# A change to a kernel

A Trainium2 kernel in Tile. Each change is traced through the code before it is run; then its result is given, and at the end why.

## The inputs

From the reference program:

~~~python
D_MODEL = 1024
BATCH = 1
SEQ = 256
DEPTH = 1
GRID_W = 64
CTX_LEN = 256
HEAD_DIM = 64
N_HEADS = 16
N_KV_HEADS = 4
GROUP = N_HEADS // N_KV_HEADS
ATTN_W = N_HEADS * HEAD_DIM
KV_W = N_KV_HEADS * HEAD_DIM
WINDOW = 128
ATTN_BLOCK = 128
ATTN_SCALE = HEAD_DIM ** -0.5
ROPE_BASE = 10000.0
ROPE_PAIRS = HEAD_DIM // 4
POOL_WINDOWS = (2, 4, 8, 16)
N_POOL_GROUPS = len(POOL_WINDOWS)
POOL_W = D_MODEL
POOL_GROUP_W = POOL_W // N_POOL_GROUPS
IN_W = ATTN_W + 2 * KV_W + POOL_W + 2 * D_MODEL
SPLIT_POINTS = (ATTN_W, ATTN_W + KV_W, ATTN_W + 2 * KV_W,
                ATTN_W + 2 * KV_W + POOL_W, ATTN_W + 2 * KV_W + POOL_W + D_MODEL)
N_EXPERTS = 32
TOP_K = 4
D_FF = D_MODEL
SWIGLU_ALPHA = 1.702
SWIGLU_LIMIT = 7.0
EXPERT_BLOCK = 128
NORM_EPS = 1e-5
NEG_INF = -1e30
EPS = 1e-6
ROPE_THETA = 10000.0
NSA_HEADS = 8
NSA_KV_GROUPS = 2
NSA_GROUP = NSA_HEADS // NSA_KV_GROUPS
NSA_WIDTH = NSA_HEADS * HEAD_DIM
KV_WIDTH = NSA_KV_GROUPS * HEAD_DIM
CMP_BLOCK = 32
def setup_inputs(seed=0):
    out = dict(first_inputs(seed))
    for name, value in second_inputs(seed + 1).items():
        if name != "x":
            out[name + "_2"] = value
    for name, value in third_inputs(seed + 2).items():
        if name != "x":
            out[name + "_3"] = value
    return out
def setup_inputs(seed=0):
    import zlib
    import numpy as np
    out = dict(_drawn_inputs(seed))
    spreads = {}
    factors = {'attn_sink': 8.0}
    for name, (base, spread) in spreads.items():
        noise = np.random.default_rng([zlib.crc32(name.encode()), seed]).standard_normal(out[name].shape)
        drawn = base * np.exp(spread * noise) if base else spread * noise
        out[name] = jnp.asarray(drawn.astype(out[name].dtype))
    for name, factor in factors.items():
        out[name] = (out[name] * factor).astype(out[name].dtype)
    return out
~~~

## The kernel

This version passes the check below. Parts that the changes do not touch are left out, as marked.

~~~python
from itertools import chain
import numpy as np
import concourse.bass as bass
from concourse import mybir
from concourse.bass import ds
F32 = mybir.dt.float32
F32R = mybir.dt.float32r
U32 = mybir.dt.uint32
I32 = mybir.dt.int32
AF = mybir.ActivationFunctionType
ALU = mybir.AluOpType
AX = mybir.AxisListType
PSUM = bass.MemoryType.PSUM
P = 128
NEG = -1e30
MOE_RING = 8
T = 256
D = 1024
class Ctx:
    pass
def bcast_rows(ap1d, n=P):
    return ap1d.unsqueeze(0).broadcast_to([n, ap1d.shape[-1]])
def in_turn(*gens, rounds=None):
    live = list(gens)
    while live and rounds != 0:
        rounds = rounds and rounds - 1
        for g in list(live):
            for _ in range(g[1]):
                if next(g[0], live) is live:
                    live.remove(g)
                    break
def step(gen, n):
    for _ in range(n):
        next(gen, None)
def body(tc, A, out, stages=("b1", "moe", "b2", "peer", "b3"), dbg=None):
    nc = tc.nc
    dbg = dbg or {}
    uid = [0]
    def nm(s):
        uid[0] += 1
        return f"{s}_{uid[0]}"
    class Pool:
        def __init__(self, name, bufs=1, nb=None, **k):
            self.nb = nb or {}
            if k.get("space") is None:
                k["reuse_waits"] = "tile"
            self.cm = tc.tile_pool(name=name, bufs=bufs, **k)
        def __enter__(self):
            self.p = self.cm.__enter__()
            return self
        def __exit__(self, *a):
            return self.cm.__exit__(*a)
        def __call__(self, tag, shape, dt=F32, bufs=None):
            bufs = self.nb.get(tag, bufs)
            kw = {} if bufs is None else {"bufs": bufs}
            return self.p.tile(list(shape), dt, tag=tag, name=nm(tag), **kw)
    mm = nc.tensor.matmul
    with Pool("cst") as cst, Pool("ring", bufs=5) as ring, Pool("psum", nb={"ps": 4, "pd": 3, "pa": 1}, space=PSUM) as psp:
        def pst():
            return psp("ps", [P, 512])
        def psd():
            return psp("pd", [P, 512])
        def psa():
            return psp("pa", [P, 512])
        K = Ctx()
        K.ring = ring
        K.flip = 0
        K.pending = None
        K.ahead = {}
        K.waiting = []
        ident = cst("ident", [P, P])
        nc.sync.dma_start(ident, A["c_ident"])
        cols = cst("cols", [P, A["p_cols"].shape[1]])
        nc.sync.dma_start(cols, A["p_cols"])
        x = cst("x", [P, 2, D])
        nc.sync.dma_start(x, A["x"].rearrange("(a p) d -> p a d", p=P))
        mhalf = cst("mhalf", [P, 4])
        nc.vector.memset(mhalf, -0.5)
        ones = cst("ones", [P, P])
        nc.vector.memset(ones, 1.0)
        mods = {}
        def col(name):
            o, n = COLS[name]
            return cols[:, o : o + n]
        def load(src):
            sh = src.shape
            n = 1
            for s in sh[1:]:
                n *= s
            v = K.ring("w", [P, 2048])[0 : sh[0], 0:n]
            if len(sh) == 3:
                v = v.rearrange("p (k n) -> p k n", k=sh[1])
            elif len(sh) == 4:
                v = v.rearrange("p (a b n) -> p a b n", a=sh[1], b=sh[2])
            nc.sync.dma_start(v, src)
            return v
        def load8(src):
            return [load(src[:, 4 * h : 4 * h + 4, :]) for h in range(2)]
        def split(pool, raw, n, eng=None):
            h = pool("wh", [P, 1024], F32R)[:, 0:n]
            l = pool("wl", [P, 1024], F32R)[:, 0:n]
            nc.scalar.copy(h, raw)
            K.flip += 1
            eng = eng or (nc.gpsimd if K.flip % 4 == 0 else nc.vector)
            eng.tensor_tensor(l, raw, h.bitcast(F32), ALU.subtract)
            return h, l
        def dense_steps(pool, hTs, halves, n=512, k0=0, kt=8):
            ps = [(psd if i < 2 else pst)() for i in range(2 * len(hTs))]
            def at(kk):
                raw = halves[kk // 4]
                raw = raw[kk % 4 // 2] if isinstance(raw, list) else raw[:, kk % 4 : kk % 4 + 2, :]
                raw = raw.rearrange("p k n -> p (k n)")
                wh, wl = split(pool, raw, 2 * n)
                for i, (hh, hl) in enumerate(hTs):
                    for a in range(2):
                        o = ps[2 * i + a][:, 0:n]
                        for m, (h, w) in enumerate(((hh, wh), (hl, wh), (hh, wl))):
                            for k in range(2):
                                ins = mm(o, h[:, kk - k0 + k, a * P : (a + 1) * P], w[:, k * n : (k + 1) * n],
                                         start=(kk == k0 and m == 0 and k == 0), stop=(kk == k0 + kt - 2 and m == 2 and k == 1))
                later(ins)
            return ps, at
        def dense(pool, hTs, halves, n=512, k0=0, kt=8):
            ps, at = dense_steps(pool, hTs, halves, n, k0, kt)
            for kk in range(k0, k0 + kt, 2):
                at(kk)
            return ps
        def dense_T(pool, hT, halves, psd=psd):
            ps = [psd(), psd()]
            hh, hl = hT
            for kk in range(0, 8, 2):
                raw = halves[kk // 4][:, kk % 4 : kk % 4 + 2, :].rearrange("p k n -> p (k n)")
                wh, wl = split(pool, raw, 1024)
                for n2 in range(2):
                    for m, (h, w) in enumerate(((hh, wh), (hl, wh), (hh, wl))):
                        for k in range(2):
                            for n in range(2):
                                c = k * 512 + (2 * n2 + n) * P
                                mm(ps[n2][:, n * T : (n + 1) * T], w[:, c : c + P], h[:, kk + k, :],
                                   start=(kk == 0 and m == 0 and k == 0 and n == 0), stop=(kk == 6 and m == 2 and k == 1), skip_group_check=True)
            return ps
        def ada_start(pool, names):
            cpad = pool("cpad", [P, 8, 32])
            nc.gpsimd.memset(cpad, 0.0)
            for j, n in enumerate(names):
                c = col(n)
                t = pool("silu", [P, 8], bufs=2)
                nc.scalar.activation(t, c, AF.Tanh, scale=0.5)
                nc.vector.tensor_scalar(t, t, 0.5, 0.5, ALU.mult, ALU.add)
                nc.vector.tensor_tensor(cpad[:, :, j], t, c, ALU.mult)
            return cpad
        def ada(pool, cpad, wdram, chunks, mod, nvec, bname, psd=psd):
            for c in chunks:
                w = load8(wdram[c])
                ps = psd()
                for j in range(2):
                    for g in range(4):
                        k = 2 * g + j
                        mm(ps[32 * g : 32 * g + 32], cpad[:, k, :], w[k // 4][:, k % 4, :], start=(j == 0), stop=(j == 1), tile_position=(0, 32 * g))
                r = pool("b2", [P, 512])
                nc.scalar.copy(r, ps)
                pt = psd()
                for b in range(4):
                    nc.tensor.transpose(pt[:, b * P : (b + 1) * P], r[:, b * P : (b + 1) * P], ident)
                pv = pt.rearrange("p (b g v) -> p b g v", b=4, g=4)
                for v in range(nvec):
                    m = lambda t: t[:, 0:16].rearrange("p (s k) -> p s k", s=2)[:, :, 2 * c : 2 * c + 2]
                    d = m(mod[:, v, :])
                    nc.vector.tensor_reduce(d, pv[:, :, :, v].rearrange("p (s k) g -> p s k g", s=2), AX.X, ALU.add)
                    nc.vector.tensor_tensor(d, d, m(col(bname)), ALU.add)
        def silu(t, name):
            c = col(name)
            nc.scalar.activation(t, c, AF.Tanh, scale=0.5)
            nc.vector.tensor_scalar(t, t, 0.5, 0.5, ALU.mult, ALU.add)
            nc.vector.tensor_tensor(t, t, c, ALU.mult)
            return t
        def later(ins=None, turns=2):
            for e in list(K.waiting):
                e[1] += 1
                if ins is None:
                    e[0]()
                elif e[1] >= turns:
                    with K.tc.issue_after(ins.ins):
                        e[0]()
                else:
                    continue
                K.waiting.remove(e)
        def ada_group(pool, sv, src, g4, mod, bname, ws=(), tag="aacc", wtag=None):
            def reduced(acc, h):
                ps = psa()
                for c in range(2):
                    mm(ps[32 * c : 32 * c + 32], ones[:, 0:32], acc[:, c * 512 : (c + 1) * 512], start=True, stop=True, tile_position=(0, 32 * c))
                r = acc[0:64, 0:512]
                nc.scalar.copy(r, ps[0:64])
                pt = psa()
                for b in range(4):
                    nc.tensor.transpose(pt[:, b * 64 : (b + 1) * 64], r[:, b * P : (b + 1) * P], ident[0:64, 0:64])
                pv = pt[:, 0:256].rearrange("p (b c v) -> p c b v", b=4, c=2)
                m = lambda t: t[:, 16 * g4 + 8 * h : 16 * g4 + 8 * h + 8].rearrange("p (c b) -> p c b", c=2)
                nc.vector.tensor_tensor(m(mod[:, 0, :]), pv[:, :, :, 0], m(col(bname)), ALU.add)
            for i in range(8):
                h, k = i // 4, 2 * (i % 4)
                if i < len(ws):
                    w = [ws[i][:, 0, :], ws[i][:, 1, :]]
                elif wtag is None:
                    w = load(src[:, k : k + 2, h * 1024 : (h + 1) * 1024])
                    w = [w[:, 0, :], w[:, 1, :]]
                else:
                    w = [pool(wtag, [P, 1024]) for _ in range(2)]
                    for j in range(2):
                        nc.sync.dma_start(w[j], src[:, k + j, h * 1024 : (h + 1) * 1024])
                    yield
                if k == 0:
                    later()
                    acc = pool(tag, [P, 1024])
                t = w[0] if k else acc
                nc.scalar.activation(t, w[0], AF.Copy, scale=sv[:, k : k + 1])
                nc.vector.scalar_tensor_tensor(t, w[1], sv[:, k + 1 : k + 2], t, ALU.mult, ALU.add)
                if k:
                    (nc.vector if k == 6 else nc.gpsimd).tensor_tensor(acc, acc, t, ALU.add)
                if k == 6:
                    K.waiting.append([lambda acc=acc, h=h: reduced(acc, h), 0])
                if wtag is None:
                    yield
        def gate_rows(pool, tag, gcol, psd=psd, g=None):
            g = pool(tag, [P, D]) if g is None else g
            for h in range(2):
                ps = psd()
                for k in range(4):
                    d = pool("diag", [P, P], bufs=2)
                    nc.vector.tensor_scalar(d, ident, gcol[:, 4 * h + k : 4 * h + k + 1], None, ALU.mult)
                    mm(ps[:, k * P : (k + 1) * P], ones, d, start=True, stop=True)
                nc.scalar.copy(g[:, h * 512 : (h + 1) * 512], ps)
            return g
        def rms_stats(pool, src, n, eps, tag="rs"):
            m = len(src)
            r = pool(tag + "_r", [P, m], bufs=2)
            for i, s in enumerate(src):
                j = pool("b4", [P, n])
                v = pool(tag + "_v", [P, 2], bufs=3)
                if i % 2 == 0:
# ... lines 242 to 247 left out
        def scaled(pool, xt, eps, tag, xs=None):
            r = rms_stats(pool, [xt[:, 0, :], xt[:, 1, :]], D, eps)
            xs = pool(tag, [P, 2, D]) if xs is None else xs
            nc.vector.tensor_scalar(xs[:, 0, :], xt[:, 0, :], r[:, 0:1], None, ALU.mult)
            nc.scalar.activation(xs[:, 1, :], xt[:, 1, :], AF.Copy, scale=r[:, 1:2])
            return r, xs
        def normed(pool, eps, tag):
# ... lines 255 to 261 left out
            for a in range(2):
                j = pool("b4", [P, D])
                nc.scalar.activation(j, x[:, a, :], AF.Square, accum_out=v[:, a : a + 1])
                nc.vector.tensor_tensor(xg[:, a, :], x[:, a, :], gb, ALU.mult)
                j = pool("b4", [P, D])
                if a:
                    nc.scalar.activation(j, xg[:, a, :], AF.Square, accum_out=v[:, 2 + a : 3 + a])
# ... lines 269 to 275 left out
            def finish():
                with K.tc.issue_after(ins.ins):
                    nc.vector.tensor_scalar(v[:, 0:2], v[:, 0:2], 1.0 / D, eps1, ALU.mult, ALU.add)
                nc.gpsimd.tensor_tensor(v[:, 0:2], v[:, 0:2], mhalf[:, 0:2], ALU.pow)
                nc.vector.tensor_scalar(x[:, 0, :], xg[:, 0, :], v[:, 0:1], None, ALU.mult)
                nc.scalar.activation(x[:, 1, :], xg[:, 1, :], AF.Copy, scale=v[:, 1:2])
            return xs, finish
        def transposed(src, ks, use):
            for k2 in ks[::2]:
                pt = pst()
                for k in (k2, k2 + 1):
                    for a in range(2):
                        nc.tensor.transpose(pt[:, (k - k2) * T + a * P : (k - k2) * T + (a + 1) * P], src[:, a, k * P : (k + 1) * P], ident)
                use(k2, pt)
        def to_T(src, dst, nk=8, scale=1.0):
            def use(k, pt):
                d = dst[:, k : k + 2, :].rearrange("p k t -> p (k t)")
                if (k // 2) % 2 == 0:
                    nc.scalar.activation(d, pt, AF.Copy, scale=scale)
                else:
                    nc.vector.tensor_scalar(d, pt, scale, None, ALU.mult)
            transposed(src, range(nk), use)
        def mod_T(src, dst, gs):
            def use(k2, pt):
                for k in (k2, k2 + 1):
                    t = pt[:, (k - k2) * T : (k - k2 + 1) * T]
                    if k % 2 == 0:
                        nc.scalar.activation(dst[:, k, :], t, AF.Copy, scale=gs[:, k : k + 1])
                    else:
                        nc.vector.tensor_scalar(dst[:, k, :], t, gs[:, k : k + 1], None, ALU.mult)
            transposed(src, range(8), use)
# ... lines 307 to 330 left out
        def gmod(pool, tag, g, sc):
            t = pool(tag, [P, 8])
            nc.vector.scalar_tensor_tensor(t, sc, 1.0, g, ALU.add, ALU.mult)
            return t
        def residual(pool, ps, gate, a, n0, n):
            t = pool("b2", [P, 512])
            nc.vector.tensor_tensor(t[:, 0:n], ps[:, 0:n], gate[:, n0 : n0 + n], ALU.mult)
            nc.vector.tensor_tensor(x[:, a, n0 : n0 + n], x[:, a, n0 : n0 + n], t[:, 0:n], ALU.add)
        def row(pool, dram, tag="row"):
            t = pool(tag, [P, D])
            nc.sync.dma_start(t, bcast_rows(dram))
            return t
        def final_norm(pool, gb, eps, dst):
            r = rms_stats(pool, [x[:, 0, :], x[:, 1, :]], D, eps)
            for a in range(2):
                nc.vector.scalar_tensor_tensor(dst[:, a, :], x[:, a, :], r[:, a : a + 1], gb, ALU.mult, ALU.mult)
# ... lines 347 to 351 left out
        def settle():
            if K.pending:
                with Pool("end") as wp:
                    final_norm(wp, *K.pending, x)
                K.pending = None
        def show(n):
            if n in dbg:
                settle()
                nc.sync.dma_start(dbg[n].rearrange("(a p) d -> p a d", p=P), x)
# ... lines 361 to 396 left out
def rope(K, pool, src, dst_ap, nh, na, cosF, sinS):
    nc = K.nc
    hw = 64 // (2 * na)
    tA = pool("b4", [P, nh * 64])
    tB = pool("b4", [P, nh * 64])
    s3 = src.rearrange("p (h d) -> p h d", h=nh)
    nc.vector.tensor_tensor(tA.rearrange("p (h d) -> p h d", h=nh), s3, cosF.unsqueeze(1).broadcast_to([P, nh, 64]), ALU.mult)
# ... lines 404 to 417 left out
def block1(K):
    nc, mm, pst, psd, A, x, ident, cst, Pool = K.nc, K.mm, K.pst, K.psd, K.A, K.x, K.ident, K.cst, K.Pool
    col, load, load8, mods = K.col, K.load, K.load8, K.mods
    nb = {"b8": 10, "b4": 5, "b2": 4, "wh": 3, "wl": 3, "aacc": 1, "aw": 2}
    with Pool("b1", nb=nb) as wp:
        mods[1] = mod = cst("mod1", [P, 2, 48])
        mods[2] = cst("mod2", [P, 1, 48])
        cpad = K.ada_start(wp, ("c", "c_ctx"))
        fill = chain(*(K.ada_group(wp, cpad[:, :, 0], A["w_ada_g"][g], g + 1, mod, "b_ada", wtag="aw") for g in range(2)),
                     K.ada_group(wp, K.silu2, A["w_ada_2"][0], 0, mods[2], "b_ada_2", wtag="aw"))
        _, xs = K.scaled(wp, x, 1e-5, "b8")
        V = wp("V", [P, 4, T])
# ... lines 430 to 458 left out
        def bias(c):
            b = wp("b2", [P, 512])
            nc.sync.dma_start(b, bcast_rows(A["b_in"][c * 512 : (c + 1) * 512]))
            return b
        krow = wp("b2", [P, 2, T])
        kdup = wp("b8", [P, 4, 512])
        KH = wp("b8", [P, 4, 512], F32R)
        KW = wp("b8", [64, 4, 512], F32R)
# ... lines 467 to 488 left out
        QT = []
# ... lines 490 to 494 left out
            def use(k, pt, qt=QT[h]):
                d = qt[:, k : k + 2, :].rearrange("p h t -> p (h t)")
                nc.scalar.activation(d, pt, AF.Copy, scale=0.125)
                nc.vector.scalar_tensor_tensor(d[64:128], pt[64:128], 0.125, d[64:128].bitcast(F32), ALU.mult, ALU.subtract)
            K.transposed(q2, range(8), use)
        OT = [wp("b8", [P, 8, T], F32R) for _ in range(2)]
        def scores(hp, a):
            step(fill, 1)
            p = wp("b4", [P, 2, 512])
            ng = wp("ng", [P, 2], bufs=3)
            es = wp("es", [P, 4], bufs=3)
# ... lines 506 to 519 left out
        for n, (hp, a) in enumerate(turns):
            (p, es), ahead = ahead, n < 15 and scores(*turns[n + 1])
            if a == 0:
                PT = [wp("b4", [P, 4, T]) for _ in range(2)]
# ... lines 524 to 547 left out
        U = wp("b8", [P, 2, D])
# ... lines 549 to 556 left out
        PL = [wp("b8", [P, 8, T], F32R) for _ in range(2)]
# ... lines 558 to 573 left out
        M = wp("b8", [P, 2, D])
        for h in range(2):
            m = [M[:, a, h * 512 : (h + 1) * 512] for a in range(2)]
            for j, (o, wn) in enumerate(((PL, "w_pool_br"), (OT, "w_attn_br"))):
# ... lines 578 to 580 left out
                G = [wp("b2", [P, 512]) for _ in range(2)]
# ... lines 582 to 601 left out
        K.later()
        g1 = K.gate_rows(wp, "b4", mod[:, 0, 16:24])
        MT = K.hl_T(wp, M, "b8", scale=0.5)
        K.base = router_base(K, wp)
# ... lines 606 to 609 left out
CAP = 64
NBIG = 4
GROUPS = [(j, j + 1) for j in [0] + list(range(2 + NBIG, 32, 2))]
for _i, _g in enumerate((1, 5, 9, 13)):
    GROUPS.insert(_g, (2 + _i,))
GROUPS_IN_TURN = [(0,), (1, 2), (3,), (4,), (5, 6), (7,), (8,), (9, 10), (11,), (12,), (13, 14), (15,), (16,), (17,)]
def router_base(K, wp):
    nc, A = K.nc, K.A
    w = wp("b2", [P, 512])[:, 0:256].rearrange("p (k n) -> p k n", k=8)
    nc.sync.dma_start(w, A["w_router"])
    br = K.cst("br", [P, 32])
    nc.sync.dma_start(br, bcast_rows(A["b_router"]))
    ps = K.pst()
    for k in range(8):
        K.mm(ps[:, 0:32], K.mods[1][:, 0, 24 + k : 25 + k].broadcast_to([P, P]), w[:, k, :], start=(k == 0), stop=(k == 7))
    nc.vector.tensor_tensor(br, ps[:, 0:32], br, ALU.add)
    return br
def moe(K):
    tc = K.tc
    nc, mm, pst, psd, A, x, ident, cst, Pool = K.nc, K.mm, K.pst, K.psd, K.A, K.x, K.ident, K.cst, K.Pool
    col, load, ones, mod = K.col, K.load, K.ones, K.mods[1]
    nb = {"b8": 1, "b4": 3, "b2": 7, "w": MOE_RING, "xd": 2, "at": 2, "po": 2, "gp": 2, "gpt": 2, "which": 2}
    with Pool("moe", nb=nb) as wp:
        turn = [0]
        early = {}
        def mload(src):
            turn[0] += 1
            if turn[0] % (5 + MOE_RING) >= MOE_RING:
                return load(src)
            v = wp("w", [P, 2048]).rearrange("p (k n) -> p k n", k=4)
            nc.sync.dma_start(v, src)
            return v
        def weights(name, c, e):
            if isinstance(e, int) and (name, c, e) in early:
                return early.pop((name, c, e))
            if isinstance(e, int):
                s = A[name][e, c]
            else:
                s = A[name][ds(e, 1), c].rearrange("o p k n -> (o p) k n")
            return [mload(s[:, 4 * h : 4 * h + 4, :]) for h in range(2)]
# ... lines 650 to 708 left out
        def onehots(js, rkp, gatep):
            po = wp("po", [P, 2, P])
            gp = wp("gp", [P, 2, P])
            n = len(js)
            for a in range(2):
                sh3 = [P, n, P // n]
                w3 = lambda t: t[:, a, :].rearrange("p (e c) -> p e c", e=n)
                b3 = lambda t: t[:, a, js[0] : js[0] + n].unsqueeze(2).broadcast_to(sh3)
                nc.vector.tensor_tensor(w3(po), iota[:, 0 : P // n].unsqueeze(1).broadcast_to(sh3), b3(rkp), ALU.is_equal)
                nc.vector.tensor_tensor(w3(gp), w3(po), b3(gatep), ALU.mult)
            return po, gp
# ... lines 720 to 733 left out
        def swiglu(psg, psl, act, n=P):
            g, s, l = [wp("b2", [P, 512])[0:n] for _ in range(3)]
            nc.vector.tensor_scalar(g, psg, 7.0, None, ALU.min)
            nc.scalar.activation(s, g, AF.Tanh, scale=0.851)
            nc.vector.tensor_scalar(l, psl, 7.0, -7.0, ALU.min, ALU.max)
            nc.vector.scalar_tensor_tensor(l, l, 1.0, g, ALU.add, ALU.mult)
            nc.vector.scalar_tensor_tensor(act, s, 1.0, l, ALU.add, ALU.mult)
        def experts(js):
            if js[0] == 0:
                return [0, 1]
            return [nc.values_load(ids[0:1, j : j + 1], engines=[mybir.EngineType.SP], min_val=0, max_val=31) for j in js]
        def group(g):
# ... lines 746 to 753 left out
            nc.scalar.copy(gpt, pt[:, 0:T])
            act = wp("b4", [P, D])
            n = P // len(js)
            which = wp("which", [P, P])
# ... lines 758 to 760 left out
            def product(ch, xt, bcol):
                ws = [weights(*ch, e) for e in es]
                ps = psd()
                for k in range(8):
                    for i in range(len(js)):
                        r = slice(i * n, (i + 1) * n)
                        mm(ps[r], xt[:, k, r], ws[i][k // 4][:, k % 4, :], start=(k == 0), stop=False, skip_group_check=True)
                mm(ps, which[0:32], bias[0:32, bcol : bcol + 512], start=False, stop=True, skip_group_check=True)
                return ps
# ... lines 770 to 835 left out
        def after(now, following):
            in_turn(*((g, 1) for g in now), rounds=4)
            for g in following:
                next(g)
            in_turn(*((g, 1) for g in now))
        sets = [[group(g) for g in t] for t in GROUPS_IN_TURN[1:]]
        next(first)
        after([first], sets[0])
        for i in range(3):
            after(sets[i], sets[i + 1])
        NI = 96
# ... lines 847 to 882 left out
        with tc.For_i(0, n_over, 1) as it:
# ... lines 884 to 894 left out
            nc.scalar.copy(gpt[0:CAP, :], pt[0:CAP, 0:T])
            act = wp("b4", [P, D])
            def one(name, c, xk, brow):
                s = A[name][ds(e, 1), c].rearrange("o p k n -> (o p) k n")
# ... lines 899 to 927 left out
def block2(K):
    nc, mm, pst, psd, A, x, ident, cst, Pool = K.nc, K.mm, K.pst, K.psd, K.A, K.x, K.ident, K.cst, K.Pool
    col, load, load8, mod = K.col, K.load, K.load8, K.mods[2]
    nb = {"b8": 5, "b4": 5, "b2": 4, "h2": 7, "wh": 2, "wl": 2}
    with Pool("b2", nb=nb) as wp:
        ahead = K.ahead.pop("ada", ())
        fill = chain(*(K.ada_group(wp, K.silu2, A["w_ada_2"][g], g, mod, "b_ada_2", ahead if g == 1 else (), tag="b8") for g in (1, 2)))
        rt = wp("rt", [P, 2, 2, 64])
        nc.sync.dma_start(rt, A["c_rope2"])
# ... lines 937 to 943 left out
        R = wp("b8", [P, 2, 14, 64])
        qr = wp("b4", [P, 2, 512])
        kd = wp("b4", [P, 2, 2, 256])
        cd = wp("b4", [P, 2, 2, 256])
        VS = wp("vs", [P, 2, 2, P])
        gl = wp("gl", [P, 2, 8, 3])
# ... lines 950 to 973 left out
        QT = wp("b4", [P, 4, T])
        PcT = wp("pct", [P, T])
        VB = wp("vb", [P, 8, 64])
        ONT, OHT = [[wp("oT", [P, 4, T], F32R, bufs=4) for _ in range(2)] for _ in range(2)]
        HQ, HF, HV, HG = [wp("hp", [P, 2, 512], bufs=4) for _ in range(4)]
        def attention():
            KB = [wp("b4", [P, 2, 512]) for _ in range(2)]
# ... lines 981 to 994 left out
            for v in range(2):
                w1 = load(A["w_c1"][v])
                X = wp("b2", [P, 2, T])
# ... lines 998 to 1001 left out
                XB = wp("b2", [P, 16, 2, 16])
# ... lines 1003 to 1028 left out
            KCB = wp("kcb", [P, 2, 32])
# ... lines 1030 to 1063 left out
            for hp in range(4):
                g = hp // 2
                po = pst()
                for a in range(2):
                    PT = wp("b4", [P, 2, 2, 2, P])
# ... lines 1069 to 1118 left out
        def recurrence():
# ... lines 1120 to 1156 left out
            S = wp("S", [P, 4, P], bufs=2)
# ... lines 1158 to 1162 left out
            for a in range(2):
# ... lines 1164 to 1195 left out
                for c in range(4):
# ... lines 1197 to 1207 left out
                    S = S2
# ... lines 1209 to 1222 left out
                d = [t[:, :, a * P : (a + 1) * P] for t in OHT]
                p3 = pt.rearrange("p (h t) -> p h t", h=4)
                nc.scalar.copy(d[0], p3)
                nc.vector.tensor_tensor(d[1], p3, d[0].bitcast(F32), ALU.subtract)
                yield
        G = {}
        def gates(h, j):
            if h == 0:
                G[j] = wp("b8", [P, 2, D])
            w = load8(A["w_in_2"][6 + 2 * j + h])
            for a, ps in enumerate(K.dense(wp, [hT], w)):
                nc.scalar.activation(G[j][:, a, h * 512 : (h + 1) * 512], ps, AF.Tanh, scale=0.5)
        for _ in attention():
            pass
        for _ in recurrence():
            pass
        for h in range(2):
            for j in range(2):
                gates(h, j)
                step(fill, 4)
        M = wp("b8", [P, 2, D])
        for h in range(2):
            w = load8(A["w_branch"][h])
            for j, o in enumerate((ONT, OHT)):
                for a, ps in enumerate(K.dense(wp, [o], w, k0=4 * j, kt=4)):
                    m = M[:, a, h * 512 : (h + 1) * 512]
                    t = wp("b2", [P, 512]) if j else m
                    nc.vector.scalar_tensor_tensor(t, G[j][:, a, h * 512 : (h + 1) * 512], 1.0, ps, ALU.add, ALU.mult)
                    if j:
                        nc.vector.tensor_tensor(m, m, t, ALU.add)
        MT = K.hl_T(wp, M, "b8", scale=0.5)
        K.later()
        g1 = K.gate_rows(wp, "b4", mod[:, 0, 16:24])
        for h in range(2):
            w = load8(A["w_out_2"][h])
            for a, ps in enumerate(K.dense(wp, [MT], w)):
                K.residual(wp, ps, g1, a, h * 512, 512)
TG = 16
JS = 64
def peer(K):
    nc, mm, pst, psd, A, x, ident, cst, Pool = K.nc, K.mm, K.pst, K.psd, K.A, K.x, K.ident, K.cst, K.Pool
    col, load, load8, mod, split = K.col, K.load, K.load8, K.mods[2], K.split
    gd = nc.dram_tensor("peer_gates", [P, 16, T // TG, 8, TG], F32).ap()
    nb = {"b16": 4, "b8": 4, "b4": 2, "b2": 6, "wh": 3, "wl": 3, "sm": 1, "aacc": 1}
    with Pool("peer", nb=nb) as wp:
        iota = wp("iota", [P, P])
        nc.sync.dma_start(iota, A["c_iota"][:, 0:P])
        gs = K.gmod(wp, "gs", col("g_ffn_2"), mod[:, 0, 32:40])
        _, xs = K.scaled(wp, x, 1e-6, "b8")
        hT = K.hl_T(wp, xs, "b8", gs=gs, sh=mod[:, 0, 24:32])
        qT = wp("b16", [P, 16, T])
        for c in range(4):
            for i, ps in enumerate(K.dense_T(wp, hT, load8(A["w_peer_q"][c]))):
                d = qT[:, 4 * c + 2 * i : 4 * c + 2 * i + 2, :].rearrange("p n t -> p (n t)")
                if i == 0:
                    nc.scalar.copy(d, ps)
                else:
                    nc.vector.tensor_copy(d, ps)
        S = wp("b16", [P, 2, 16, P])
        sk = load(A["peer_keys"])
        for a in range(2):
            for n4 in range(4):
                ps = pst()
                for n in range(4):
                    mm(ps[:, n * P : (n + 1) * P], qT[:, 4 * n4 + n, a * P : (a + 1) * P], sk[:, 4 * n4 + n, :], start=True, stop=True)
                nc.scalar.copy(S[:, a, 4 * n4 : 4 * n4 + 4, :].rearrange("p n k -> p (n k)"), ps)
        def top16(src, val, idx):
            nc.vector.max(val[:, 0:8], src)
            nc.vector.max_index(idx[:, 0:8], val[:, 0:8], src)
            nc.vector.match_replace(src, val[:, 0:8], src, -3e38)
            nc.vector.max(val[:, 8:16], src)
            nc.vector.max_index(idx[:, 8:16], val[:, 8:16], src)
        SLT = wp("slt", [P, 3, T])
        sh = [P, 4, 16, 16]
        def selection():
            for a in range(2):
                val = wp("sm", [P, 16, 16])
                idx = wp("smu", [P, 16, 16], U32)
                idf = wp("smf", [P, 16, 16])
                tv = wp("tv", [P, 8, 16])
                tp = wp("tp", [P, 8, 16], U32)
                kf = [wp("kf", [P, 8, 16], bufs=2) for _ in range(2)]
                sel = wp("sel", [P, 3, P])
                v4 = val.rearrange("p (h s) k -> p h s k", s=2)
                i4 = idf.rearrange("p (h s) k -> p h s k", s=2)
                for h4 in range(0, 8, 4):
                    r = slice(h4, h4 + 4)
                    for n in range(2 * h4, 2 * h4 + 8):
                        top16(S[:, a, n, :], val[:, n, :], idx[:, n, :])
                        if n % 4 == 3:
                            yield
                    C = wp("b4", [P, 4, 16, 16])
                    nc.vector.tensor_tensor(C, v4[:, r, 0, :].unsqueeze(3).broadcast_to(sh), v4[:, r, 1, :].unsqueeze(2).broadcast_to(sh), ALU.add)
                    for h in range(h4, h4 + 4):
                        top16(C[:, h - h4].rearrange("p a b -> p (a b)"), tv[:, h, :], tp[:, h, :])
                    yield
                nc.scalar.copy(idf, idx)
                pk = [wp("pk", [P, 8, 16], U32, bufs=2) for _ in range(2)]
                nc.vector.tensor_scalar(pk[0], tp, 4, None, ALU.logical_shift_right)
                nc.vector.tensor_scalar(pk[1], tp, 15, None, ALU.bitwise_and)
                for v in range(2):
                    nc.vector.tensor_copy(kf[v], pk[v])
                    for h4 in range(0, 8, 4):
                        r = slice(h4, h4 + 4)
                        C = wp("b4", [P, 4, 16, 16])
                        nc.vector.tensor_tensor(C, kf[v][:, r, :].unsqueeze(3).broadcast_to(sh), iota[:, 0:16].unsqueeze(1).unsqueeze(1).broadcast_to(sh), ALU.is_equal)
                        nc.vector.tensor_tensor(C, C, i4[:, r, v, :].unsqueeze(2).broadcast_to(sh), ALU.mult)
                        nc.vector.tensor_reduce(sel[:, v, 16 * h4 : 16 * h4 + 64].rearrange("p (h k) -> p h k", h=4), C, AX.X, ALU.add)
                    yield
                g = sel[:, 2, :].rearrange("p (h k) -> p h k", h=8)
                nc.vector.tensor_tensor(g, tv, tv[:, :, 0:1].broadcast_to([P, 8, 16]), ALU.subtract)
                nc.scalar.activation(g, g, AF.Exp)
                z = wp("z", [P, 8])
                nc.vector.tensor_reduce(z, g, AX.X, ALU.add)
                nc.vector.reciprocal(z, z)
                nc.vector.tensor_tensor(g, g, z.unsqueeze(2).broadcast_to([P, 8, 16]), ALU.mult)
                pt = psd()
                for v in range(3):
                    nc.tensor.transpose(pt[:, v * P : (v + 1) * P], sel[:, v, :], ident)
                nc.vector.tensor_copy(SLT[:, :, a * P : (a + 1) * P], pt[:, 0 : 3 * P].rearrange("p (v t) -> p v t", v=3))
                for tg in range(a * P // TG, (a + 1) * P // TG):
                    st = wp("b8", [P, P, TG])
                    for q in range(TG // 4):
                        t0 = tg * TG + q * 4
                        o1, o2 = [wp("b2", [P, 4, P]) for _ in range(2)]
                        for v, o in enumerate((o1, o2)):
                            nc.vector.tensor_tensor(o, iota.unsqueeze(1).broadcast_to([P, 4, P]), SLT[:, v, t0 : t0 + 4].unsqueeze(2).broadcast_to([P, 4, P]), ALU.is_equal)
                        ps = psd()
                        for i in range(4):
                            nc.scalar.activation(o1[:, i, :], o1[:, i, :], AF.Copy, scale=SLT[:, 2, t0 + i : t0 + i + 1])
                            mm(ps[:, i * P : (i + 1) * P], o1[:, i, :], o2[:, i, :], start=True, stop=True)
                        nc.scalar.copy(st[:, :, 4 * q : 4 * q + 4].rearrange("p j t -> p t j"), ps.rearrange("p (t j) -> p t j", t=4))
                    nc.sync.dma_start(gd[:, :, tg, :, :].rearrange("p b j t -> p b (j t)"), st.rearrange("p (b j) t -> p b (j t)", b=16))
                    yield
        hh, hl = hT
        def up(j, dst, eng):
            u = load(A["peer_u"][j // 4][:, j % 4 : j % 4 + 2, :])
            ps = pst()
            for i in range(2):
                wh, wl = split(wp, u[:, i, :], 1024, eng)
                o = ps[:, i * T : (i + 1) * T]
                for k in range(8):
                    c = slice(k * P, (k + 1) * P)
                    mm(o, wh[:, c], hh[:, k, :], start=(k == 0), stop=False)
                    mm(o, wh[:, c], hl[:, k, :], start=False, stop=False)
                for k in range(8):
                    mm(o, wl[:, k * P : (k + 1) * P], hh[:, k, :], start=False, stop=(k == 7))
            nc.scalar.activation(dst, ps, AF.Gelu_apprx_tanh)
        gt = {}
        def down(j, a2, first, last):
            v = load(A["peer_v"][j // 4][:, j % 4 : j % 4 + 2, :])
            if j % 8 == 0:
                gt[0] = wp("b8", [P, T // TG, 8, TG])
                nc.sync.dma_start(gt[0].rearrange("p g j t -> p (g j t)"), gd[:, j // 8].rearrange("p g j t -> p (g j t)"))
            w = a2.rearrange("p (j t) -> p j t", j=2)
            gj = gt[0][:, :, j % 8 : j % 8 + 2, :].rearrange("p g j t -> p j g t")
            nc.vector.tensor_tensor(w.rearrange("p j (g t) -> p j g t", t=TG), w.rearrange("p j (g t) -> p j g t", t=TG), gj, ALU.mult)
            h = wp("b2", [P, 2, T], F32R)
            l = wp("b2", [P, 2, T], F32R)
            nc.scalar.copy(h, w)
            nc.vector.tensor_tensor(l, w, h.bitcast(F32), ALU.subtract)
            for i in range(2):
                vh, vl = split(wp, v[:, i, :], 1024, nc.vector)
                f, s = first and i == 0, last and i == 1
                parts = ((h, vh), (l, vh), (h, vl))
                for n, (p, q) in enumerate(parts):
                    for a in range(2):
                        for c in range(2):
                            ins = mm(acc[2 * a + c], p[:, i, a * P : (a + 1) * P], q[:, c * 512 : (c + 1) * 512], start=(f and n == 0), stop=(s and n == 2))
            K.later(ins, 1)
        K.mods[3] = cst("mod3", [P, 1, 48])
        sv = K.silu(K.silu2, "c_3")
        fill = chain(*(K.ada_group(wp, sv, A["w_ada_3"][g], g, K.mods[3], "b_ada_3") for g in range(3)))
        held = []
        def first_columns():
            for j in range(0, JS, 2):
                if j % 16 == 0:
                    held.append(wp("b16", [P, 16 * T]))
                up(j, held[-1][:, (j % 16) * T : (j % 16 + 2) * T], nc.gpsimd)
                yield
        in_turn((selection(), 1), (first_columns(), 1))
        acc = [psd(), psd(), psd(), pst()]
        for j in range(JS, P, 2):
            a2 = wp("b2", [P, 2 * T])
            up(j, a2, nc.vector)
            if j > JS:
                down(j - 2, prev, j == JS + 2, False)
            prev = a2
            step(fill, 1)
        K.later()
        down(P - 2, prev, False, False)
        g2 = K.gate_rows(wp, "b4", mod[:, 0, 40:48], pst)
        K.pending = (load(bcast_rows(A["g_final_2"])), 1e-6)
        for j in range(0, JS, 2):
            down(j, held[j // 16][:, (j % 16) * T : (j % 16 + 2) * T], False, j == JS - 2)
        for a in range(2):
            for c in range(2):
                K.residual(wp, acc[2 * a + c], g2, a, c * 512, 512)
def block3(K):
    nc, mm, pst, psd, A, x, ident, cst, Pool = K.nc, K.mm, K.pst, K.psd, K.A, K.x, K.ident, K.cst, K.Pool
    col, load, load8, mod = K.col, K.load, K.load8, K.mods[3]
    nb = {"b8": 4, "b4": 6, "b2": 7, "f2": 10, "wh": 4, "wl": 4}
    with Pool("b3", nb=nb) as wp:
        dist = wp("dist", [P, 2, T])
        nc.sync.dma_start(dist, A["c_dist"])
        gs = K.gmod(wp, "gs", col("g_mix_3"), mod[:, 0, 8:16])
        xs, finish = K.normed(wp, 1e-6, "b8")
        hT = K.hl_T(wp, xs, "b8", gs=gs, sh=mod[:, 0, 0:8])
        finish()
        def proj_T(c):
            return [p.rearrange("p (n t) -> p n t", n=2) for p in K.dense_T(wp, hT, load8(A["w_in_3"][c]))]
        QT = wp("b4", [P, 4, T])
        KB = wp("b8", [P, 4, 2, T])
        nc.gpsimd.memset(KB, 0.0)
        V = wp("b4", [P, 2, 512])
        for i, ps in enumerate(proj_T(1)):
            nc.scalar.copy(KB[0:64, 2 * i : 2 * i + 2, 0, :], ps[0:64])
            nc.vector.tensor_copy(KB[64:128, 2 * i : 2 * i + 2, 1, :], ps[64:128])
        for i, ps in enumerate(proj_T(0)):
            nc.scalar.activation(QT[:, 2 * i : 2 * i + 2, :], ps, AF.Copy, scale=0.125)
        for a, ps in enumerate(K.dense(wp, [hT], load8(A["w_in_3"][2]))):
            nc.scalar.copy(V[:, a, :], ps)
        orow = wp("b4", [P, 2, 512])
        for hp in range(4):
            po = pst()
            for a in range(2):
                nk = P * (a + 1)
                ps = pst()
                mm(ps[:, 0 : 2 * nk].rearrange("p (i k) -> p i k", i=2), QT[:, hp, a * P : (a + 1) * P], KB[:, hp, :, 0:nk], start=True, stop=True)
                s = wp("b2", [P, 2, T])
                m = wp("m2", [P, 2], bufs=3)
                z = wp("z2", [P, 2], bufs=3)
                for i in range(2):
                    nc.vector.scalar_tensor_tensor(s[:, i, 0:nk], dist[:, a, 0:nk], 2.0 ** -(2 * hp + i + 1), ps[:, i * nk : (i + 1) * nk], ALU.mult, ALU.add)
                nc.vector.tensor_reduce(m, s[:, :, 0:nk], AX.X, ALU.max)
                nc.vector.tensor_scalar(m, m, -1.0, None, ALU.mult)
                for i in range(2):
                    nc.scalar.activation(s[:, i, 0:nk], s[:, i, 0:nk], AF.Exp, bias=m[:, i : i + 1], accum_out=z[:, i : i + 1])
                nc.vector.reciprocal(z, z)
                pT = wp("b2", [P, 2, 2, P])
                pt = pst()
                for i in range(2):
                    for k in range(a + 1):
                        nc.tensor.transpose(pt[:, (i * (a + 1) + k) * P : (i * (a + 1) + k + 1) * P], s[:, i, k * P : (k + 1) * P], ident)
                nc.scalar.copy(pT[:, :, 0 : a + 1, :], pt[:, 0 : 2 * nk].rearrange("p (i k q) -> p i k q", i=2, k=a + 1))
                for i in range(2):
                    h = 2 * hp + i
                    for k in range(a + 1):
                        mm(po[:, a * P + i * 64 : a * P + i * 64 + 64], pT[:, i, k, :], V[:, k, h * 64 : h * 64 + 64], start=(k == 0), stop=(k == a))
                nc.vector.tensor_tensor(orow[:, a, 2 * hp * 64 : (2 * hp + 2) * 64].rearrange("p (i d) -> p i d", i=2), po[:, a * P : (a + 1) * P].rearrange("p (i d) -> p i d", i=2),
                                        z.unsqueeze(2).broadcast_to([P, 2, 64]), ALU.mult)
        ra = K.rms_stats(wp, [orow[:, 0, :], orow[:, 1, :]], 512, 1e-6, tag="ra")
        for a in range(2):
            nc.vector.tensor_scalar(orow[:, a, :], orow[:, a, :], ra[:, a : a + 1], None, ALU.mult)
        zc = wp("zc", [P, 4])
        nc.vector.memset(zc, 0.0)
        OT = K.hl_T(wp, orow, "b4", nk=4, gs=col("g_attn_out_3"), sh=zc)
        cw, cb = col("conv_w_3"), col("conv_b_3")
        UT = wp("ut", [P, 4, T])
        CT = wp("ct", [P, 4, T + 2])
        VT = wp("vt", [P, 4, T])
        VH = [wp("vh", [P, 4, T], F32R, bufs=2) for _ in range(2)]
        nc.vector.memset(CT[:, :, 0:2], 0.0)
        for i, ps in enumerate(proj_T(3)):
            nc.scalar.copy(UT[:, 2 * i : 2 * i + 2, :], ps)
        for i, ps in enumerate(proj_T(4)):
            nc.vector.tensor_tensor(CT[:, 2 * i : 2 * i + 2, 2 : T + 2], UT[:, 2 * i : 2 * i + 2, :], ps, ALU.mult)
        for c in range(4):
            y = VT[:, c, :]
            nc.scalar.activation(y, CT[:, c, 0:T], AF.Identity, bias=cb[:, c : c + 1], scale=cw[:, c : c + 1])
            nc.vector.scalar_tensor_tensor(y, CT[:, c, 1 : T + 1], cw[:, 4 + c : 5 + c], y, ALU.mult, ALU.add)
            nc.vector.scalar_tensor_tensor(y, CT[:, c, 2 : T + 2], cw[:, 8 + c : 9 + c], y, ALU.mult, ALU.add)
        for i, ps in enumerate(proj_T(5)):
            v = VT[:, 2 * i : 2 * i + 2, :]
            nc.vector.tensor_tensor(v, v, ps, ALU.mult)
        sq = UT
        nc.scalar.activation(sq, VT, AF.Square)
        pss = psd()
        for a in range(2):
            for c in range(4):
                mm(pss[:, a : a + 1], sq[:, c, a * P : (a + 1) * P], K.ones[:, 0:1], start=(c == 0), stop=(c == 3))
        rc = wp("rc", [P, 2])
        nc.vector.tensor_scalar(rc, pss[:, 0:2], 1.0 / 512, 1e-6, ALU.mult, ALU.add)
        nc.gpsimd.tensor_tensor(rc, rc, K.mhalf[:, 0:2], ALU.pow)
        for c in range(4):
            g = col("g_conv_out_3")[:, c : c + 1]
            nc.scalar.activation(VH[0][:, c, :], VT[:, c, :], AF.Copy, scale=g)
            nc.vector.scalar_tensor_tensor(VH[1][:, c, :], VT[:, c, :], g, VH[0][:, c, :].bitcast(F32), ALU.mult, ALU.subtract)
        g1 = K.gate_rows(wp, "gr", mod[:, 0, 16:24])
        for h in range(2):
            w = load8(A["w_out_3"][h])
            tv = []
            for a, ps in enumerate(K.dense(wp, [VH], w, k0=4, kt=4)):
                t = wp("f2", [P, 512])
                nc.scalar.activation(t, ps, AF.Copy, scale=rc[:, a : a + 1])
                tv.append(t)
            for a, ps in enumerate(K.dense(wp, [OT], w, k0=0, kt=4)):
                nc.vector.tensor_tensor(tv[a], tv[a], ps, ALU.add)
                K.residual(wp, tv[a], g1, a, h * 512, 512)
        gs2 = K.gmod(wp, "gs2", col("g_ffn_3"), mod[:, 0, 32:40])
        _, xs = K.scaled(wp, x, 1e-6, "b8")
        fT = K.hl_T(wp, xs, "b8", gs=gs2, sh=mod[:, 0, 24:32])
        g2 = K.gate_rows(wp, "gr", mod[:, 0, 40:48])
        fw, fb = col("ffn_conv_w_3"), col("ffn_conv_b_3")
        gf = K.row(wp, A["g_final_3"])
        acc = [psd(), psd(), psd(), pst()]
        def conv(ps, c):
            y = wp("f2", [P, 2, T])
            for i in range(2):
                s = ps[:, i * T : (i + 1) * T]
                nc.scalar.activation(y[:, i, :], s, AF.Identity, bias=fb[:, c + i : c + i + 1], scale=fw[:, 88 + c + i : 89 + c + i])
                nc.vector.scalar_tensor_tensor(y[:, i, 1:T], s[:, 0 : T - 1], fw[:, 44 + c + i : 45 + c + i], y[:, i, 1:T], ALU.mult, ALU.add)
                nc.vector.scalar_tensor_tensor(y[:, i, 2:T], s[:, 0 : T - 2], fw[:, c + i : c + i + 1], y[:, i, 2:T], ALU.mult, ALU.add)
            return y
        def up(f):
            pv, pg = K.dense_T(wp, fT, load8(A["w_up_3"][f]), pst)
            yv = conv(pv, 2 * f)
            yg = conv(pg, 22 + 2 * f)
            t = wp("f2", [P, 2, T])
            nc.scalar.activation(t, yg, AF.Tanh, scale=0.5)
            nc.vector.scalar_tensor_tensor(t, t, 1.0, yg, ALU.add, ALU.mult)
            nc.vector.scalar_tensor_tensor(t, t, 0.5, yv, ALU.mult, ALU.mult)
            h = wp("f2", [P, 2, T], F32R)
            l = wp("f2", [P, 2, T], F32R)
            nc.scalar.copy(h, t)
            nc.vector.tensor_tensor(l, t, h.bitcast(F32), ALU.subtract)
            return h, l
        def down(f, hl):
            wd = load(A["w_down_3"][f])
            for i in range(2):
                wh, wl = K.split(wp, wd[:, i, :], 1024)
                for n, (p, q) in enumerate(((hl[0], wh), (hl[1], wh), (hl[0], wl))):
                    for a in range(2):
                        for c in range(2):
                            mm(acc[2 * a + c], p[:, i, a * P : (a + 1) * P], q[:, c * 512 : (c + 1) * 512],
                               start=(f == 0 and i == 0 and n == 0), stop=(f == 10 and i == 1 and n == 2))
# ... lines 1559 to 1569 left out
def _chunk(w, n=512):
    k, m = w.shape
    return np.ascontiguousarray(w.reshape(k // P, P, m // n, n).transpose(2, 1, 0, 3))
def _cols(v):
    return np.ascontiguousarray(v.reshape(-1, P).T)
_COL_NAMES = ["c", "c_ctx", "c_2", "c_3", "b_ada", "b_ada_2", "b_ada_3", "norm1_g", "norm2_g", "g_mix_2", "g_ffn_2",
              "g_mix_3", "g_ffn_3", "pool_scale", "conv_w_3", "conv_b_3", "g_attn_out_3", "g_conv_out_3", "ffn_conv_w_3",
              "ffn_conv_b_3"]
_COL_N = {"c": 8, "c_ctx": 8, "c_2": 8, "c_3": 8, "b_ada": 48, "b_ada_2": 48, "b_ada_3": 48, "norm1_g": 8, "norm2_g": 8,
          "g_mix_2": 8, "g_ffn_2": 8, "g_mix_3": 8, "g_ffn_3": 8, "pool_scale": 8, "conv_w_3": 12, "conv_b_3": 4,
          "g_attn_out_3": 4, "g_conv_out_3": 4, "ffn_conv_w_3": 132, "ffn_conv_b_3": 44}
COLS = {}
# ... lines 1582 to 1585 left out
def _rope_tab(ang, na):
    c, s = np.cos(ang.astype(np.float64)), np.sin(ang.astype(np.float64))
    cf = np.stack([c, c], axis=2).reshape(T, 64)
    sf = np.stack([-s, s], axis=2).reshape(T, 64)
    t = np.stack([cf, sf], axis=1).astype(np.float32)
    return np.ascontiguousarray(t.reshape(2, P, 2, 64).transpose(1, 0, 2, 3))
def constants():
    f = np.float32
    C = {}
# ... lines 1595 to 1628 left out
    same = (s[:, None] // 32) == (s[None, :] // 32)
# ... lines 1630 to 1635 left out
def layout(I):
    f = lambda n: np.asarray(I[n])
    A = {}
# ... lines 1639 to 1695 left out
def kernel(**inputs):
    import concourse.bacc as _bacc
    import concourse.tile as _tile
    from concourse.bass_utils import run_bass_kernel_spmd as _run
    nc = _bacc.Bacc("TRN2", target_bir_lowering=False, num_devices=1)
    arrays, aps = {}, {}
    for name, a in layout(inputs).items():
        a = np.ascontiguousarray(a)
        arrays[f"in_{name}"] = a
        aps[name] = nc.dram_tensor(f"in_{name}", a.shape, mybir.dt.from_np(a.dtype), kind="ExternalInput").ap()
    out = nc.dram_tensor("out_0_dram", (T, D), F32, kind="ExternalOutput").ap()
# ... lines 1707 to 1711 left out
~~~

## The check

Each version is built for the chip and then run in the instruction-level simulator with its race detector on. The run must end, and the outputs must be finite and agree with the reference within bounds. A version can fail by a data race, a semaphore race, a deadlock, NaN or inf, wrong values, a read of memory that it has not written, or a refusal by the build. The simulator fills memory that was never written with NaN and refuses most reads of bytes that still belong to an earlier tile. Tile gives a tile its slot at its first write; tiles of one tag take their slots in the order in which the code first writes them, while other ready work may be reordered; a deadlock over slots is found when the kernel is built.

## Change 1, to the kernel above

~~~diff
--- before.py
+++ after.py
@@ -1,4 +1,4 @@
-from itertools import chain
+from itertools import chain, cycle
 import numpy as np
 import concourse.bass as bass
 from concourse import mybir
@@ -96,9 +96,8 @@
             return v
         def load8(src):
             return [load(src[:, 4 * h : 4 * h + 4, :]) for h in range(2)]
-        def split(pool, raw, n, eng=None):
-            h = pool("wh", [P, 1024], F32R)[:, 0:n]
-            l = pool("wl", [P, 1024], F32R)[:, 0:n]
+        def split(pool, raw, n, eng=None, tags=("wh", "wl")):
+            h, l = [pool(t, [P, 1024], F32R)[:, 0:n] for t in tags]
             nc.scalar.copy(h, raw)
             K.flip += 1
             eng = eng or (nc.gpsimd if K.flip % 4 == 0 else nc.vector)
@@ -1355,11 +1354,12 @@
                     nc.sync.dma_start(gd[:, :, tg, :, :].rearrange("p b j t -> p b (j t)"), st.rearrange("p (b j) t -> p b (j t)", b=16))
                     yield
         hh, hl = hT
+        spare = cycle([("wh", "wl")] * 3 + [("b4", "b4")])
         def up(j, dst, eng):
             u = load(A["peer_u"][j // 4][:, j % 4 : j % 4 + 2, :])
             ps = pst()
             for i in range(2):
-                wh, wl = split(wp, u[:, i, :], 1024, eng)
+                wh, wl = split(wp, u[:, i, :], 1024, eng, next(spare) if j >= JS else ("wh", "wl"))
                 o = ps[:, i * T : (i + 1) * T]
                 for k in range(8):
                     c = slice(k * P, (k + 1) * P)
@@ -1382,7 +1382,7 @@
             nc.scalar.copy(h, w)
             nc.vector.tensor_tensor(l, w, h.bitcast(F32), ALU.subtract)
             for i in range(2):
-                vh, vl = split(wp, v[:, i, :], 1024, nc.vector)
+                vh, vl = split(wp, v[:, i, :], 1024, nc.vector, next(spare))
                 f, s = first and i == 0, last and i == 1
                 parts = ((h, vh), (l, vh), (h, vl))
                 for n, (p, q) in enumerate(parts):
~~~

### Trace

1. The diff, hunk by hunk.
 - The import gains `cycle`.
 - `split` takes a `tags` pair, defaulting to `("wh", "wl")`. Both tiles stay `[P, 1024]` F32R, sliced to `n`.
 - In `peer`, `spare` repeats three `("wh", "wl")` pairs, then one `("b4", "b4")`. `up` draws from it only when `j >= JS`.
 - `down` draws from it on both of its splits, for every j.
 - No semaphore, PSUM bank or DRAM index changes.

2. Do other callers see a difference? `dense_steps`, `dense_T` and block3's `down` omit `tags`. The comprehension builds h from "wh" and then l from "wl", as before. Nothing changes there.

3. Is the size or the operand type a problem? In `peer`, "b4" holds `[P, 4, 16, 16]` F32, which is 1024 × 4 = 4096 bytes, and the new tiles are 1024 × 4 = 4096 bytes. The slot size stays and `"b4": 2` stays, so SBUF does not grow. The borrowed tiles are declared F32R, and ScalarE and VectorE write them in SBUF. The matmuls read them under the same dtype as the "wh" and "wl" tiles. This closes.

4. Who else holds "b4" in `peer`? There are three visible kinds of user. `rms_stats` uses `pool("b4", [P, n])` early on. `selection` uses `C = wp("b4", ...)`. Last comes `g2 = K.gate_rows(wp, "b4", mod[:, 0, 40:48], pst)`, where `g = pool(tag, [P, D]) if g is None else g`. `hl_T` is left out, but its visible call precedes the borrowing. While `selection` and `first_columns` alternate, j < 64, so `up` passes the plain tags and takes no "b4" slot.

5. The draw order in the second loop, counting draws from 0, is as follows.
 - j=64: `up` takes 0 and 1, both plain.
 - j=66: `up` takes 2 and 3, and draw 3 is the "b4" pair. `down(64)` takes 4 and 5.
 - j=68: `up` takes 6 and 7, and 7 is "b4".
 - Middle trip j=96: `up` takes 62 and 63, and 63 is "b4".
 - j=126: `up` takes 122 and 123, and `down(124)` takes 124 and 125.
 - After the loop, `down(126)` takes 126 and 127, and 127 is "b4".

 Can two slots serve these? One pair fills both. The next pair's h waits for the last readers of the earlier pair, which are matmuls already earlier in code order and need nothing from the later pair. Each pair therefore drains, and this part closes.

6. Then `g2` is created. Its first write is `nc.scalar.copy(g[:, h * 512 : (h + 1) * 512], ps)`, after pair 127 in code order for the tag. It takes one of the two slots once that pair drains. When does it let go? Its readers are `K.residual(wp, acc[2 * a + c], g2, ...)`, which come after the final loop `for j in range(0, JS, 2)`. Those read `acc`, whose accumulation ends with `last and i == 1` at j=62.

7. Does the final loop draw "b4" while `g2` lives? `down(0)` takes draws 128 and 129, and `down(2)` takes 130 and 131. Since 131 mod 4 = 3, i=1 of `down(2)` asks for two "b4" tiles. Its h is written by `nc.scalar.copy(h, raw)` and takes the one slot `g2` does not hold. Its l is written by `eng.tensor_tensor(l, raw, h.bitcast(F32), ALU.subtract)` and needs another slot.

8. Can either slot be freed first? The h slot cannot: the instruction that writes l reads h, and the matmuls `(h, vh)` and `(l, vh)` read that tile too. The `g2` slot cannot: its release follows the residuals, they follow the last matmul into `acc`, and that chain includes the matmul `(h, vl)` of this same `down(2)`, which reads the unwritten l. The cycle is l → slot of `g2` → residual → `acc` complete → matmul with l.

9. Could reordering break the cycle? First writes within one tag keep code order, so `g2` is placed before pair 131. Even another placement would leave `g2`, h and l needing three slots at some point, unless `g2` came after every down. Code order excludes that. `nb.get(tag, bufs)` gives 2, and `gate_rows` passes no larger count.

10. Is there an earlier fault in values or races? The split arithmetic is the same under either tag, and the second loop's pairs are ordered by slot reuse. `K.later` only adds queue order behind an existing matmul, and its `reduced` uses "aacc" and `psa`. Nothing met before step 8 fails.

11. Weighing: the slot cycle at draw 131 holds on every schedule and would be met while slots are assigned in the build, before any instruction runs. The forecast is a deadlock over the two "b4" slots, with `g2` holding one of them across the last downs.

Verdict before the run: it deadlocks (chance of passing: 3 in 100).

### Result

The version deadlocked.

~~~text
DeadlockException: Deadlock detected!
Tile b4_3122_16940 (needed by I-16942, InstTensorTensor from kernel.py::104) is waiting for a slot of tag 'b4' of pool 'peer' (bufs=2); all of that tag's slots are held by b4_3096_16844, b4_3121_16939.
Tile wh_3141_17042 (needed by I-17044, InstTensorCopy from kernel.py::101) is waiting for a slot of tag 'wh' of pool 'peer' (bufs=3); all of that tag's slots are held by wh_3126_16962, wh_3128_16978, wh_3133_17001.
Tile w_3152_17113 (needed by I-17114, InstDMACopy from kernel.py::95) is waiting for a slot of tag 'w' of pool 'ring' (bufs=5); all of that tag's slots are held by w_3107_16873, w_3116_16916, w_3130_16994, w_3137_17033, w_3145_17074.
Tile b2_3140_17039 (needed by I-17041, InstTensorTensor from kernel.py::1383) is waiting for a slot of tag 'b2' of pool 'peer' (bufs=6); all of that tag's slots are held by b2_3117_16919, b2_3124_16958, b2_3125_16959, b2_3131_16997, b2_3132_16998, b2_3139_17038.
If the tiles on a line above must be live at the same time, raise bufs= for their tag or give some of them another tag.
  line 1707, in kernel: with _tile.TileContext(nc) as tc:
~~~

## Trying a fix

Steps 6 to 8 found this fault: on the first line of the message, tag 'b4' (bufs=2), the holders b4_3096_16844 and b4_3121_16939 match `g2` and the h of draw 131, while b4_3122_16940 is the l that `eng.tensor_tensor` must write. The wh, w and b2 lines follow from it.

~~~diff
--- before.py
+++ after.py
@@ -1412,8 +1412,8 @@
         K.later()
         down(P - 2, prev, False, False)
-        g2 = K.gate_rows(wp, "b4", mod[:, 0, 40:48], pst)
         K.pending = (load(bcast_rows(A["g_final_2"])), 1e-6)
         for j in range(0, JS, 2):
             down(j, held[j // 16][:, (j % 16) * T : (j % 16 + 2) * T], False, j == JS - 2)
+        g2 = K.gate_rows(wp, "b4", mod[:, 0, 40:48], pst)
         for a in range(2):
             for c in range(2):
~~~

With `g2` written after the last `down`, both "b4" slots serve only pairs, and each pair drains through matmuls already earlier in the code. `g2` then waits only for pair 191. Every borrowed split stays, and no buffer is added. In PSUM `acc` holds one of the four "ps" slots, so `gate_rows` finds room. The remaining risk is a fault in values or ordering that the deadlock hid, which looks small. Chance of passing: 93 in 100.

The patched version passed the check.

The run confirms that the build orders its slots with `g2` written after the last `down`, and that the values hold; the patched version was not run on a chip. The patch cures the fault. All borrowed splits stay, but the gate rows can no longer be formed before or beside the early downs of the last loop. Passing plain tags in that loop is another place to mend.

## Why change 1 failed

The deciding rule, from the message and the code: a slot is freed only after its tile's last use (for these tiles, the last reader), and three live tiles do not fit `bufs=2`. Before the change the splits of the last loop took only "wh" and "wl", so `g2` could hold its "b4" slot until the `K.residual` calls and nothing in that loop asked for the other one.

On a chip. The build stops while the instructions are being ordered, so no program exists and nothing reaches a chip.

The trace in hindsight. Steps 6 to 8 decided it, and their draw numbers and lifetimes hold. Step 9 already named the order that would escape the cycle, `g2` after every down, and the patched version takes it. The result bears out step 5: the pairs before `g2` had drained, since neither "b4" holder belonged to them. Step 4 relied for `hl_T` on its visible call alone. No second fault showed when the patched version ran.

To carry over. When a helper borrows slots of a tag, follow the borrowing through every later call of that helper, and check whether the tiles of the tag that are held until after those calls, together with the tiles that one borrow needs at the same time, outnumber its slots.
